# A change to a kernel

A Trainium2 kernel in Tile for eight cores. Each change is traced through the code before it is run; then its result is given, and at the end why.

## The inputs

From the reference program:

~~~python
D_MODEL = 1024
BATCH = 1
SEQ = 512
DEPTH = 1
N_HEADS = 8
HEAD_DIM = 128
GDN_WIDTH = N_HEADS * HEAD_DIM
SC_WIDTH = D_MODEL
CONV_W = 3
CHUNK = 64
D_FF = 4 * D_MODEL
LN_EPS = 1e-5
RMS_EPS = 1e-6
L2_EPS = 1e-6
DEEPNORM_ALPHA = (2 * DEPTH) ** 0.25
DEEPNORM_BETA = (8 * DEPTH) ** -0.25
IN_SPLITS = (3 * GDN_WIDTH,
             GDN_WIDTH,
             2 * N_HEADS,
             2 * N_HEADS,
             SC_WIDTH,
             SC_WIDTH,
             SC_WIDTH,
             D_MODEL,
             D_MODEL)
IN_COLS = sum(IN_SPLITS)
kernel_name = 'hybrid_gdn_shortconv_deepnorm_encoder'
_drawn_inputs = setup_float32
def setup_float32(seed: int = 0) -> dict:
    key = jax.random.key(0)
    ks = jax.random.split(key, 20)
    f32 = jnp.float32
    nrm = lambda k, shape, s: jax.random.normal(k, shape, f32) * s
    x = jax.random.normal(ks[0], (BATCH, SEQ, D_MODEL), f32)
    w_in = nrm(ks[1], (DEPTH, D_MODEL, IN_COLS), D_MODEL ** -0.5)
    conv_qkv = nrm(ks[2], (DEPTH, CONV_W, 3 * GDN_WIDTH), CONV_W ** -0.5)
    a_log = jnp.log(jax.random.uniform(ks[3], (DEPTH, 2, N_HEADS), f32, 1.0, 16.0))
    dt = jnp.exp(jax.random.uniform(ks[4], (DEPTH, 2, N_HEADS), f32,
                                    math_log(1e-3), math_log(1e-1)))
    dt_bias = dt + jnp.log(-jnp.expm1(-dt))
    gdn_norm_w = 1.0 + nrm(ks[5], (DEPTH, HEAD_DIM), 0.02)
    w_o_gdn = nrm(ks[6], (DEPTH, GDN_WIDTH, D_MODEL), GDN_WIDTH ** -0.5)
    conv_sc = nrm(ks[7], (DEPTH, CONV_W, SC_WIDTH), CONV_W ** -0.5)
    w_o_sc = nrm(ks[8], (DEPTH, SC_WIDTH, D_MODEL), SC_WIDTH ** -0.5)
    w_out = nrm(ks[9], (DEPTH, D_MODEL, D_MODEL), DEEPNORM_BETA * D_MODEL ** -0.5)
    ln1_g = 1.0 + nrm(ks[10], (DEPTH, D_MODEL), 0.02)
    ln1_b = nrm(ks[11], (DEPTH, D_MODEL), 0.02)
    w_up = nrm(ks[12], (DEPTH, D_MODEL, D_FF), D_MODEL ** -0.5)
    b_up = nrm(ks[13], (DEPTH, D_FF), 0.02)
    w_down = nrm(ks[14], (DEPTH, D_FF, D_MODEL), DEEPNORM_BETA * D_FF ** -0.5)
    b_down = nrm(ks[15], (DEPTH, D_MODEL), 0.02)
    ln2_g = 1.0 + nrm(ks[16], (DEPTH, D_MODEL), 0.02)
    ln2_b = nrm(ks[17], (DEPTH, D_MODEL), 0.02)
    return {'x': x, 'w_in': w_in, 'conv_qkv': conv_qkv, 'a_log': a_log, 'dt_bias': dt_bias,
            'gdn_norm_w': gdn_norm_w, 'w_o_gdn': w_o_gdn, 'conv_sc': conv_sc, 'w_o_sc': w_o_sc,
            'w_out': w_out, 'ln1_g': ln1_g, 'ln1_b': ln1_b, 'w_up': w_up, 'b_up': b_up,
            'w_down': w_down, 'b_down': b_down, 'ln2_g': ln2_g, 'ln2_b': ln2_b}
def setup_float32(seed=0):
    import zlib
    import numpy as np
    out = dict(_drawn_inputs(seed))
    spreads = {}
    factors = {'gdn_norm_w': 22.599,
     'ln1_g': 2.792,
     'ln1_b': 2.751,
     'b_up': 4.773,
     'b_down': 18.726,
     'ln2_g': 8.122,
     'ln2_b': 8.191}
    for name, (base, spread) in spreads.items():
        noise = np.random.default_rng([zlib.crc32(name.encode()), seed]).standard_normal(out[name].shape)
        drawn = base * np.exp(spread * noise) if base else spread * noise
        out[name] = jnp.asarray(drawn.astype(out[name].dtype))
    for name, factor in factors.items():
        out[name] = (out[name] * factor).astype(out[name].dtype)
    return out
def setup_inputs():
    return {k: jnp.asarray(v).astype(jnp.bfloat16) for k, v in setup_float32(0).items()}
~~~

## The kernel

This version passes the check below.

~~~python
import contextlib
import numpy as np
import ml_dtypes
import concourse.bass as bass
from concourse import mybir
BF = mybir.dt.bfloat16
F32 = mybir.dt.float32
AF = mybir.ActivationFunctionType
OP = mybir.AluOpType
ALPHA = 2.0 ** 0.25
GROUPS = [list(range(8))]
AXES = ("core_a", "core_b", "hbm")
LEVELS = (2, 4, 8, 16, 32, 64)
def input_shard_spec():
    return {
        "w_up": (None, None, AXES),
        "b_up": (None, AXES),
        "w_down": (None, AXES, None),
    }
def _const_table():
    idx = np.arange(128)
    eye = np.eye(128)
    cols = []
    for d in range(2):
        bad = idx[None, :] < idx[:, None] if d == 0 else idx[None, :] > idx[:, None]
        cols.append(np.where(bad, -1e30, 0.0))
    cols.append(1.0 - eye)
    for d in range(2):
        first = (idx % 2) == 0
        near = (idx[:, None] // 2) == (idx[None, :] // 2)
        rows = first if d == 0 else ~first
        cols.append(-1.0 * (near & rows[:, None] & ~rows[None, :]))
    for d in range(2):
        for s in LEVELS:
            low = (idx // s) % 2 == 0
            f = low if d == 0 else ~low
            near = (idx[:, None] // (2 * s)) == (idx[None, :] // (2 * s))
            m = eye - (near & ~f[:, None] & f[None, :])
            cols.append(m[:, f])
    cols.append(((idx[:, None] - idx[None, :]) % 16 == 0) / 1024.0)
    cols.append((idx[:, None] == idx[None, :] // 16) * 1.0)
    return np.concatenate(cols, axis=1).astype(ml_dtypes.bfloat16)
def kernel(tc, ins, outs):
    nc = tc.nc
    V, S, G, PE = nc.vector, nc.scalar, nc.gpsimd, nc.tensor
    tab = nc.inline_tensor(_const_table(), name="tab")
    x = ins["x"][0]
    w_in = ins["w_in"][0]
    out = outs[0][0]
    with contextlib.ExitStack() as st:
        sb = st.enter_context(tc.sbuf_pool(name="sb", bufs=1))
        ps = st.enter_context(tc.psum_pool(name="ps", bufs=1))
        def T(shape, dt=BF, name=None, tag=None, bufs=1):
            if tag is None:
                return sb.tile(shape, dt, name=name)
            return sb.tile(shape, dt, name=name, tag=tag, bufs=bufs)
        cnt = [0]
        def P(tag, dt=F32, bufs=2):
            cnt[0] += 1
            shape = [128, 512] if dt == F32 else [128, 1024]
            return ps.tile(shape, dt, tag=tag, bufs=bufs, name="%s_%d" % (tag, cnt[0]))
        oA = T([128, 8, 64], name="oA")
        scA = T([128, 8, 64], name="scA")
        gA = T([128, 8, 2, 64], name="gA")
        x1A = [T([128, 8, 8, 16], name="x1A%d" % i) for i in range(4)]
        rcv = [T([128, 8, 128], name="rcv%d" % i) for i in range(4)]
        outb = [T([128, 1024], name="outb%d" % i) for i in range(4)]
        dests = [oA, scA, gA, *x1A, *rcv, *outb]
        cc = st.enter_context(
            tc.collective(replica_groups=GROUPS, shared_outs=[t[:] for t in dests], sems=len(dests))
        )
        semof = {id(t): s for t, s in zip(dests, cc.sems)}
        def send(dst, src, dst_ap=None, **kw):
            sem = semof[id(dst)]
            inc = cc.remote_dma_broadcast_einops(dst[:] if dst_ap is None else dst_ap, src, remote_sem=sem, **kw)
            cc.wait_inc(sem, inc, acquire=[dst[:]])
        st.enter_context(tc.manual_schedule())
        wm = T([128, 512], name="wm")
        V.memset(wm[:], 0.0)
        epsln = T([128, 1], F32, name="epsln")
        V.memset(epsln[:], 1e-5)
        warm = T([128, 4], F32, name="warm")
        S.activation(warm[:, 0:1], epsln[:], AF.Softplus)
        vpid = nc.vector.partition_id()
        def spin(p, n, cols=512):
            for _ in range(n):
                PE.matmul(p[:, 0:cols], lhsT=wm[:, 0:128], rhs=wm[:, 0:cols], start=True, stop=True)
        wp = P("pj")
        spin(wp, 6)
        ident = T([128, 128], name="ident")
        G.memset(ident[:], 0.0)
        G.affine_select(out=ident[:], in_=ident[:], compare_op=OP.not_equal, fill=1.0, base=0,
                        pattern=[[-1, 128]], channel_multiplier=1)
        ones32 = T([128, 128], name="ones32")
        G.memset(ones32[:], 1.0)
        tri = []
        for d in range(2):
            t = T([128, 128], name="tri%d" % d)
            sgn = 1 if d == 0 else -1
            G.affine_select(out=t[:], in_=ones32[:], compare_op=OP.is_ge, fill=0.0, base=0,
                            pattern=[[sgn, 128]], channel_multiplier=-sgn)
            tri.append(t)
        rows = T([64, 128], name="rows")
        G.memset(rows[:], 0.0)
        rms1 = T([128, 128], name="rms1")
        G.memset(rms1[:], 1.0 / 128)
        mean1 = T([128, 128], name="mean1")
        G.memset(mean1[:], 1.0 / 1024)
        onec = T([128, 1], name="onec")
        G.memset(onec[:], 1.0)
        epsq = T([128, 1], F32, name="epsq")
        G.memset(epsq[:], 128e-6 * 4e-6)
        ecst = T([128, 2], F32, name="ecst")
        G.memset(ecst[:], float(np.e))
        halfc = T([128, 4], F32, name="halfc")
        G.memset(halfc[:], 0.5)
        xrt = T([128, 4, 1024], name="xrt", tag="xr")
        xr = [xrt[:, i] for i in range(4)]
        for i in range(4):
            nc.sync.dma_start(out=xr[i], in_=x[i * 128:(i + 1) * 128, :])
        wab = T([128, 8, 32], name="wab")
        nc.sync.dma_start(out=wab[:], in_=w_in[:, 4096:4128].rearrange("(k p) c -> p k c", p=128))
        pid = nc.sync.partition_id()
        rowt = T([64, 1024], name="rowt")
        adt = T([128, 2, 16], name="adt")
        S.dma_start(out=adt[:, 0, :], in_=ins["a_log"][0:1].rearrange("o d h -> o (d h)").to_broadcast([128, 16]))
        S.dma_start(out=adt[:, 1, :], in_=ins["dt_bias"][0:1].rearrange("o d h -> o (d h)").to_broadcast([128, 16]))
        S.dma_start(out=rowt[0:9, :], in_=ins["conv_qkv"][0].rearrange("t (g c) -> (t g) c", g=3))
        S.dma_start(out=rowt[32:35, :], in_=ins["conv_sc"][0])
        rowb = T([32, 128], name="rowb")
        def load_w(name, col, width=128, n=1):
            t = T([128, 8, width], name=name, tag="w%d" % width, bufs=7 if width == 128 else 1)
            src = w_in[:, bass.ds(pid * width + col, width)].rearrange("(k p) c -> p k c", p=128)
            for h in range(n):
                ks = slice(h * 8 // n, (h + 1) * 8 // n)
                nc.sync.dma_start(out=t[:, ks, :], in_=src[:, ks, :])
            return t
        wk = load_w("wk", 1024, n=2)
        ctab = T([128, 1664], name="ctab")
        nc.sync.dma_start(out=ctab[:, 0:384], in_=tab[:, 0:384])
        wq = load_w("wq", 0)
        nc.sync.dma_start(out=ctab[:, 384:1664], in_=tab[:, 384:1664])
        wv = load_w("wv", 2048)
        nc.sync.dma_start(out=rowb[0:8, :], in_=ins["ln1_g"][0].rearrange("(k c) -> k c", k=8))
        nc.sync.dma_start(out=rowb[8:16, :], in_=ins["ln1_b"][0].rearrange("(k c) -> k c", k=8))
        nc.sync.dma_start(out=rowb[16:20, :], in_=ins["b_up"][0].rearrange("(f c) -> f c", f=4))
        nc.sync.dma_start(out=rowb[20:21, :], in_=ins["gdn_norm_w"][0:1, :])
        wz = load_w("wz", 3072)
        wg = load_w("wg", 4128 + 3072, 256)
        wscc = load_w("wscc", 4128 + 1024)
        wscx = load_w("wscx", 4128 + 2048)
        wscb = load_w("wscb", 4128)
        rq = T([8, 2, 128], name="rq")
        nc.sync.dma_start(out=rq[:, 0, :], in_=ins["ln1_b"][0].rearrange("(q c) -> q c", q=8))
        nc.sync.dma_start(out=rq[:, 1, :], in_=ins["b_down"][0].rearrange("(q c) -> q c", q=8))
        def load_big(name, src, n, tag=None):
            t = T([128, 8, 1024], name=name, tag=tag)
            v = src.rearrange("(k p) c -> p k c", p=128)
            step = 8 // n
            for i in range(n):
                nc.sync.dma_start(out=t[:, i * step:(i + 1) * step, :], in_=v[:, i * step:(i + 1) * step, :])
            return t
        wosc = load_big("wosc", ins["w_o_sc"][0], 2, tag="wb")
        wog = load_big("wog", ins["w_o_gdn"][0], 2)
        wout = load_big("wout", ins["w_out"][0], 2)
        wup = T([128, 8, 512], name="wup")
        nc.sync.dma_start(out=wup[:], in_=ins["w_up"][0].rearrange("(k p) c -> p k c", p=128))
        wdn = T([128, 4, 1024], name="wdn", tag="xr")
        nc.sync.dma_start(out=wdn[:], in_=ins["w_down"][0].rearrange("(k p) c -> p k c", p=128))
        ln2 = T([128, 2, 128], name="ln2")
        for j, nm in enumerate(("ln2_g", "ln2_b")):
            nc.sync.dma_start(out=ln2[:, j, :], in_=ins[nm][0].rearrange("(q c) -> q c", q=8).unsqueeze(1).to_broadcast([8, 16, 128]))
        big = [ctab[:, d * 128:(d + 1) * 128] for d in range(2)]
        nident = ctab[:, 256:384]
        m1 = [ctab[:, 384 + d * 128:384 + (d + 1) * 128] for d in range(2)]
        lvm = [[ctab[:, 640 + (d * 6 + l) * 64:640 + (d * 6 + l + 1) * 64] for l in range(6)] for d in range(2)]
        def bc(ap, n):
            return ap.unsqueeze(1).to_broadcast([128, n, ap.shape[-1]])
        def bl(ap, n):
            return ap.unsqueeze(2).to_broadcast([128, ap.shape[-1], n])
        def c4(ap):
            return ap.rearrange("p (c t) -> p c t", c=4)
        def mm(o, l, r, a=True, z=True, **kw):
            PE.matmul(o, lhsT=l, rhs=r, start=a, stop=z, **kw)
        def ck(c):
            return slice(c * 128, (c + 1) * 128)
        xT = T([128, 8, 512], name="xT")
        for i in range(4):
            for h, (tag, eng) in enumerate((("z", V.tensor_copy), ("u", S.copy))):
                p = P(tag, BF)
                for k in range(4):
                    PE.transpose(p[:, ck(k)], xr[i][:, ck(h * 4 + k)], ident[:])
                eng(xT[:, h * 4:h * 4 + 4, ck(i)], p[:, 0:512].rearrange("p (k t) -> p k t", k=4))
        pab = P("g")
        for c in range(4):
            for k in range(8):
                mm(pab[:, c * 32:(c + 1) * 32], xT[:, k, ck(c)], wab[:, k, :], k == 0, k == 7)
        adsel = T([128, 2], F32, name="adsel")
        V.tensor_copy(adsel[:].unsqueeze(2), adt[:, 1, :].rearrange("p (d h) -> p d h", d=2)[:, :, bass.ds(vpid, 1)])
        alsel = T([128, 2], F32, name="alsel")
        V.tensor_copy(alsel[:].unsqueeze(2), adt[:, 0, :].rearrange("p (d h) -> p d h", d=2)[:, :, bass.ds(vpid, 1)])
        aexp = T([128, 2], F32, name="aexp")
        G.tensor_tensor(aexp[:], ecst[:], alsel[:], op=OP.pow)
        V.tensor_copy(rows[0:9, :].unsqueeze(1), rowt[0:9, :].rearrange("p (h c) -> p h c", h=8)[:, bass.ds(vpid, 1), :])
        V.tensor_copy(rows[32:35, :].unsqueeze(1), rowt[32:35, :].rearrange("p (h c) -> p h c", h=8)[:, bass.ds(vpid, 1), :])
        abv = pab[:, 0:128].rearrange("p (c y h) -> p y c h", c=4, y=4)
        absel = T([128, 4, 4], F32, name="absel")
        V.tensor_copy(absel[:].unsqueeze(3), abv[:, :, :, bass.ds(vpid, 1)])
        sm = T([128, 4, 8], F32, name="sm")
        av, sp, g8, binv = (sm[:, i, :] for i in range(4))
        V.tensor_tensor(av.rearrange("p (d c) -> p d c", d=2), absel[:, 0:2, :], bl(adsel[:], 4), op=OP.add)
        eb = T([128, 8], F32, name="eb")
        V.tensor_scalar(eb[:].rearrange("p (d c) -> p d c", d=2), absel[:, 2:4, :], -1.0, 80.0, op0=OP.mult, op1=OP.min)
        S.activation(sp, av, AF.Softplus)
        S.activation(eb[:], eb[:], AF.Exp)
        ghi = T([128, 8], name="ghi")
        glo = T([128, 8], name="glo")
        V.scalar_tensor_tensor(g8.rearrange("p (d c) -> p d c", d=2), sp.rearrange("p (d c) -> p d c", d=2), -1.0,
                               bl(aexp[:], 4), op0=OP.mult, op1=OP.mult)
        V.tensor_copy(ghi[:], g8)
        V.tensor_tensor(glo[:], g8, ghi[:], op=OP.subtract)
        prow = P("g", BF)
        PE.transpose(prow[:, 0:64], rows[:], ident[0:64, 0:64])
        cw = T([128, 64], F32, name="cw")
        V.tensor_copy(cw[:], prow[:, 0:64])
        def taps(cols, name, eng=G):
            t = T([128, 3, 128], name=name)
            for j, c in enumerate(cols):
                eng.tensor_scalar(t[:, j, :], ident[:], cw[:, c:c + 1], None, op0=OP.mult)
            return t
        tk = taps((1, 4, 7), "tk", V)
        tq = taps((0, 3, 6), "tq")
        def proj(p, w, ks, off=0):
            for k in ks:
                mm(p[:], w[:, k, off:off + 128], xT[:, k, :], k == 0, k == 7)
        def conv(y, t, src):
            mm(y[:], t[:, 1, :], src[:], True, False)
            mm(y[:, 1:512], t[:, 0, :], src[:, 0:511], False, False)
            mm(y[:, 0:511], t[:, 2, :], src[:, 1:512], False, True)
        def silu2(y, r):
            th = T([128, 512], F32, name=r.name + "t", tag="ct", bufs=2)
            S.activation(th[:], y[:], AF.Tanh, scale=0.5)
            V.scalar_tensor_tensor(r[:], th[:], 1.0, y[:], op0=OP.add, op1=OP.mult)
        env = {}
        kT, qT, vT = (T([128, 512], name=n) for n in ("kT", "qT", "vT"))
        jobs, pending = [], []
        def flush():
            while pending:
                pending.pop(0)()
        def bg(n=1):
            for _ in range(n):
                if not jobs:
                    return
                dep, fn = jobs.pop(0)
                if dep:
                    flush()
                e = fn()
                if e:
                    pending.append(e)
        def add(fn, dep=False):
            jobs.append((dep, fn))
        def add_proj(w, evac, off=0):
            box = {}
            def step(j):
                if j == 0:
                    box["p"] = P("pj")
                proj(box["p"], w, (2 * j, 2 * j + 1), off)
                return (lambda: evac(box["p"])) if j == 3 else None
            return [lambda j=j: step(j) for j in range(4)]
        def raw(name):
            def evac(p):
                env[name] = T([128, 512], name=name, tag="cs", bufs=2)
                S.copy(env[name][:], p[:])
            return evac
        def j_conv(tf, name, r):
            def run():
                y = P("g")
                conv(y, tf(), env[name])
                return lambda: silu2(y, r)
            return run
        def j_tok(srcT, name, scale=None):
            def run():
                p = P("g", BF)
                for c in range(4):
                    PE.transpose(p[:, ck(c)], srcT[:, ck(c)], ident[:])
                def evac():
                    t = env[name] = T([128, 4, 128], name=name)
                    if scale is None:
                        S.copy(t[:], c4(p[:, 0:512]))
                    else:
                        V.tensor_tensor(t[:], c4(p[:, 0:512]), bl(scale(), 128), op=OP.mult)
                return evac
            return run
        def j_keys():
            run = j_tok(kT, "ktok")()
            def evac():
                run()
                srt = env["srt"] = T([128, 4], F32, name="srt")
                G.tensor_tensor(srt[:], ssp[:], halfc[:], op=OP.pow)
                G.tensor_tensor(srt[:], srt[:], halfc[:], op=OP.mult)
                for nm, row in (("ke", 0), ("kd", 1)):
                    env[nm] = []
                    for d in range(2):
                        t = T([128, 4, 128], name="%s%d" % (nm, d))
                        lo = (1 if nm == "ke" else 0) if d == 0 else (0 if nm == "ke" else 1)
                        G.tensor_tensor(t[:, lo:lo + 3], env["ktok"][:, lo:lo + 3], bl(egx[:, row, d * 4 + lo:d * 4 + lo + 3], 128), op=OP.mult)
                        env[nm].append(t)
                dg, dgl = env["dg"], env["dgl"] = [], []
                for d in range(2):
                    t = T([128, 2, 128], name="dgl%d" % d)
                    for i in range(2):
                        G.tensor_scalar(t[:, i, :], ident[:], egx[:, 2, d * 4 + 1 + i:d * 4 + 2 + i], None, op0=OP.mult)
                    dgl.append(t)
                for d in range(2):
                    t = T([128, 4, 128], name="dg%d" % d)
                    lo = 1 - d
                    G.tensor_tensor(t[:, lo:lo + 3], bc(ident[:], 3), bl(egx[:, 0, d * 4 + lo:d * 4 + lo + 3], 128), op=OP.mult)
                    dg.append(t)
            return evac
        def j_att():
            pa = P("g")
            for c in range(4):
                mm(pa[:, ck(c)], kT[:, ck(c)], qT[:, ck(c)])
            def evac():
                env["AT"] = []
                att = T([128, 4, 128], name="att")
                S.copy(att[:], c4(pa[:]))
                for d in range(2):
                    t = T([128, 4, 128], name="AT%d" % d)
                    G.tensor_tensor(t[:], att[:], dti[d][:], op=OP.mult)
                    env["AT"].append(t)
                q2 = env["q2"] = T([128, 512], name="q2")
                S.activation(q2[:], qT[:], AF.Square, scale=0.128)
            return evac
        def e_z(pz):
            zt = T([128, 512], F32, name="zt", tag="ct", bufs=2)
            S.activation(zt[:], pz[:], AF.Tanh, scale=0.5)
            zz = T([128, 512], F32, name="zz", tag="ct", bufs=2)
            S.activation(zz[:], pz[:], AF.Copy, scale=env["nwh"][:])
            zg = env["zg"] = T([128, 512], name="zg")
            G.tensor_scalar(zt[:], zt[:], 1.0, None, op0=OP.add)
            G.tensor_tensor(zg[:], zt[:], zz[:], op=OP.mult)
        def e_scc(p):
            env["scc"] = T([128, 512], name="scc")
            S.copy(env["scc"][:], p[:])
        def e_scx(p):
            env["prod"] = T([128, 512], name="prod")
            V.tensor_tensor(env["prod"][:], p[:], env["scc"][:], op=OP.mult)
            sc_conv()
        def sc_conv():
            prod = env["prod"]
            scy, yl, yr = (T([128, 512], F32, name=n) for n in ("scy", "scyl", "scyr"))
            G.tensor_scalar(scy[:], prod[:], cw[:, 33:34], None, op0=OP.mult)
            G.tensor_scalar(yl[:, 1:512], prod[:, 0:511], cw[:, 32:33], None, op0=OP.mult)
            G.tensor_scalar(yr[:, 0:511], prod[:, 1:512], cw[:, 34:35], None, op0=OP.mult)
            G.tensor_tensor(scy[:, 1:512], scy[:, 1:512], yl[:, 1:512], op=OP.add)
            G.tensor_tensor(scy[:, 0:511], scy[:, 0:511], yr[:, 0:511], op=OP.add)
            env["scy"] = scy
        def e_scb(p):
            scT = T([128, 512], name="scT")
            V.tensor_tensor(scT[:], p[:], env["scy"][:], op=OP.mult)
            send(scA, scT[:], rearrange="R p (g S a) -> S p R (g a)", sizes={"g": 4, "a": 16})
        def e_gate(b):
            def evac(p):
                if b == 0:
                    env["gs"], env["gt"] = T([128, 2, 512], name="gs"), T([128, 2, 512], name="gt")
                gs, gt = env["gs"], env["gt"]
                S.activation(gt[:, b, :], p[:], AF.Tanh, scale=0.5)
                V.tensor_scalar(gs[:, b, :], gt[:, b, :], 0.5, 0.5, op0=OP.mult, op1=OP.add)
                if b:
                    send(gA, gs[:].rearrange("p b t -> p (b t)"), dst_ap=gA[:].rearrange("p r b t -> p r (b t)"),
                         rearrange="R p (g S a) -> S p R (g a)", sizes={"g": 8, "a": 16})
            return evac
        def f_small():
            prow = P("g", BF)
            PE.transpose(prow[:, 0:21], rowb[0:21, :], ident[0:21, 0:21])
            cb = T([128, 21], F32, name="cb")
            V.tensor_copy(cb[:], prow[:, 0:21])
            nwh = T([128, 1], F32, name="nwh")
            V.tensor_scalar(nwh[:], cb[:, 20:21], 0.5, None, op0=OP.mult)
            b1c = T([128, 8], name="b1c")
            V.tensor_copy(b1c[:], cb[:, 8:16])
            xmy = T([128, 8, 64], name="xmy")
            V.tensor_copy(xmy[:].rearrange("p k (g a) -> p (k g) a", g=4).unsqueeze(2),
                          xT[:].rearrange("p k (g s a) -> p (k g) s a", g=4, a=16)[:, :, bass.ds(vpid, 1), :])
            env.update(cb=cb, nwh=nwh, b1c=b1c, xmy=xmy)
            yield
        def j_small():
            for _ in f_small():
                pass
        Q, VV, Z = add_proj(wq, raw("qs")), add_proj(wv, raw("vs_")), add_proj(wz, e_z)
        CC, CX, CB = add_proj(wscc, e_scc), add_proj(wscx, e_scx), add_proj(wscb, e_scb)
        G0, G1 = add_proj(wg, e_gate(0)), add_proj(wg, e_gate(1), 128)
        D = True
        vtok = j_tok(vT, "vs", lambda: env["srt"][:])
        for fn in (*Q, *VV, j_conv(lambda: tq, "qs", qT), j_keys, j_small, Z[0], Z[1], Z[2], Z[3], j_conv(lambda: tv, "vs_", vT), G0[0],
                   j_att, G0[1], G0[2], G0[3], j_tok(qT, "qtok"), vtok, G1[0], G1[1], G1[2], G1[3], *CC, *CX, *CB):
            add(fn)
        kp = P("pj")
        proj(kp, wk, range(8))
        ks = T([128, 512], name="ks", tag="cs", bufs=2)
        S.copy(ks[:], kp[:])
        zf = [[T([128, 4, 128], name="zf%d_%d" % (d, l), tag="zf%d" % (d * 6 + l)) for l in range(6)] for d in range(2)]
        def zinit(ls, eng):
            for l in ls:
                for d in range(2):
                    eng.tensor_copy(zf[d][l][:], bc(ident[:], 4))
        zinit((0, 1), V)
        pgc = P("u")
        for d in range(2):
            mm(pgc[:, d * 4:d * 4 + 4], tri[d][:], ghi[:, d * 4:d * 4 + 4], True, False)
            mm(pgc[:, d * 4:d * 4 + 4], tri[d][:], glo[:, d * 4:d * 4 + 4], False, True)
        mm(pgc[:, 8:16], ones32[:], ghi[:], True, False)
        mm(pgc[:, 8:16], ones32[:], glo[:], False, True)
        gex = T([128, 3, 8], F32, name="gex")
        ngc = T([128, 8], F32, name="ngc")
        V.tensor_scalar(ngc[:], pgc[:, 0:8], -1.0, None, op0=OP.mult)
        V.tensor_copy(gex[:, 0, :], pgc[:, 0:8])
        V.tensor_copy(gex[:, 2, :], pgc[:, 8:16])
        V.tensor_tensor(gex[:, 1, :], gex[:, 2, :], gex[:, 0, :], op=OP.subtract)
        V.tensor_scalar(binv, eb[:], 1.0, None, op0=OP.add)
        egx = T([128, 3, 8], F32, name="egx")
        S.activation(egx[:], gex[:], AF.Exp)
        dti = []
        tv = taps((2, 5, 8), "tv", V)
        zinit((2, 3), V)
        def decay_mm(d):
            p = P("z")
            for c in range(4):
                n = d * 4 + c
                mm(p[:, ck(c)], ghi[:, n:n + 1].to_broadcast([128, 128]), tri[d][:], True, False)
                mm(p[:, ck(c)], glo[:, n:n + 1].to_broadcast([128, 128]), tri[d][:], False, False)
                mm(p[:, ck(c)], ident[:], big[d], False, True)
            return p
        def decay_exp(d, p, cs):
            if not cs[0]:
                dti.append(T([128, 4, 128], name="dti%d" % d))
            for c in cs:
                S.activation(dti[d][:, c, :], p[:, ck(c)], AF.Exp, bias=ngc[:, d * 4 + c:d * 4 + c + 1])
        pd0 = decay_mm(0)
        yk = P("g")
        conv(yk, tk, ks)
        pd1 = decay_mm(1)
        silu2(yk, kT)
        decay_exp(0, pd0, (0, 1, 2, 3))
        ksq = T([128, 512], name="ksq")
        V.tensor_tensor(ksq[:], kT[:], kT[:], op=OP.mult)
        decay_exp(1, pd1, (0, 1, 2, 3))
        bg(2)
        pg = P("g")
        for c in range(4):
            mm(pg[:, ck(c)], kT[:, ck(c)], kT[:, ck(c)])
        pss = P("u")
        for c in range(4):
            mm(pss[:, c:c + 1], ksq[:, ck(c)], onec[:])
        N, U, Tm, nm_ = [], [], [], []
        for d in range(2):
            N.append(T([128, 4, 128], name="N%d" % d, tag="N%d" % d))
            nm_.append(T([128, 4, 128], name="Nm%d" % d, tag="Nm%d" % d))
            Tm.append(T([128, 4, 128], name="Tm%d" % d, tag="Tm%d" % d))
            U.append(T([128, 4, 128], name="U%d" % d))
        ssp = T([128, 4], F32, name="ssp")
        V.tensor_scalar(ssp[:], pss[:, 0:4], 4e-6, None, op0=OP.add)
        ai = T([128, 8], F32, name="ai")
        V.tensor_tensor(ai[:].rearrange("p (d c) -> p d c", d=2), binv.rearrange("p (d c) -> p d c", d=2),
                        bc(ssp[:], 2), op=OP.mult)
        aa = T([128, 8], F32, name="aa")
        V.reciprocal(aa[:], ai[:])
        flush()
        def nmat(d):
            for c in range(4):
                V.scalar_tensor_tensor(N[d][:, c, :], pg[:, ck(c)], aa[:, d * 4 + c:d * 4 + c + 1], dti[d][:, c, :],
                                       op0=OP.mult, op1=OP.mult)
            V.tensor_tensor(nm_[d][:], N[d][:], bc(m1[d], 4), op=OP.mult)
            G.affine_select(out=N[d][:], in_=N[d][:], compare_op=OP.not_equal, fill=1.0, base=0,
                            pattern=[[0, 4], [-1, 128]], channel_multiplier=1)
            p = P("u")
            mm(c4(p[:]), ident[:], bc(ident[:], 4), True, False)
            bg(2 if d == 0 else 0)
            for c in range(4):
                mm(p[:, ck(c)], nm_[d][:, c, :], ident[:], False, c == 3)
            S.copy(Tm[d][:], c4(p[:]))
        nmat(0)
        bg(2)
        nmat(1)
        for d in range(2):
            V.tensor_tensor(U[d][:], nm_[d][:], bc(ident[:], 4), op=OP.add)
        zinit((4, 5), G)
        def half(ap, s, hf):
            return ap.rearrange("p c (q two s) -> p c q two s", two=2, s=s)[:, :, :, hf, :]
        def half1(ap, s, hf):
            return ap.rearrange("p (q two s) -> p q two s", two=2, s=s)[:, :, hf, :]
        FH = [(0, 1), (1, 0)]
        FILL = ((2, 3), (2, 2), (2, 3), (2, 2), (2, 2), (2, 2))
        for l, s in enumerate(LEVELS):
            pz, pu = [], []
            for d in range(2):
                F, H = FH[d]
                p = P("z")
                for c in range(4):
                    mm(p[:, c * 64:(c + 1) * 64], N[d][:, c, :], half1(Tm[d][:, c, :], s, F))
                pz.append(p)
            for d in range(2):
                F, H = FH[d]
                V.tensor_tensor(half(zf[d][l][:], s, F), pz[d][:, 0:256].rearrange("p (c q s) -> p c q s", c=4, s=s),
                                bc(lvm[d][l], 4).rearrange("p c (q s) -> p c q s", s=s), op=OP.mult)
            flush()
            bg(FILL[l][0])
            for d in range(2):
                F, H = FH[d]
                z = zf[d][l]
                p = P("u")
                if s < 64:
                    for c in range(4):
                        mm(p[:, 256 + c * 64:256 + (c + 1) * 64], U[d][:, c, :], half1(z[:, c, :], s, F))
                for c in range(4):
                    mm(p[:, c * 64:(c + 1) * 64], z[:, c, :], half1(U[d][:, c, :], s, H))
                pu.append(p)
            for d in range(2):
                F, H = FH[d]
                if s < 64:
                    (S.copy if d == 0 else V.tensor_copy)(half(Tm[d][:], s, F), pu[d][:, 256:512].rearrange("p (c q s) -> p c q s", c=4, s=s))
            for d in range(2):
                F, H = FH[d]
                S.copy(half(U[d][:], s, H), pu[d][:, 0:256].rearrange("p (c q s) -> p c q s", c=4, s=s))
            bg(FILL[l][1])
        na = T([128, 8], F32, name="na")
        V.tensor_scalar(na[:], aa[:], -1.0, None, op0=OP.mult)
        S.activation(warm[:, 1:2], env["gs"][:, 1, 0:1], AF.Abs_reciprocal_sqrt, bias=epsln[:])
        ke, kd, dg, dgl, AT, qtok, vs, q2 = (env[n] for n in ("ke", "kd", "dg", "dgl", "AT", "qtok", "vs", "q2"))
        un, wn, pw, pn = [], [], [], []
        LO = [1, 0]
        for d in range(2):
            p = P("z")
            for c in range(4):
                mm(p[:, ck(c)], U[d][:, c, :], vs[:, c, :])
            pn.append(p)
            p = P("g")
            for c in range(LO[d], LO[d] + 3):
                mm(p[:, ck(c)], U[d][:, c, :], ke[d][:, c, :])
            pw.append(p)
            un.append(T([128, 4, 128], name="un%d" % d, tag="Tm%d" % d))
            wn.append(T([128, 4, 128], name="wn%d" % d, tag="N%d" % d))
        V.tensor_tensor(un[0][:], c4(pn[0][:]), bl(aa[:, 0:4], 128), op=OP.mult)
        for c in range(3):
            S.activation(wn[1][:, c, :], pw[1][:, ck(c)], AF.Copy, scale=na[:, 4 + c:5 + c])
        V.tensor_tensor(wn[0][:, 1:4], c4(pw[0][:])[:, 1:4], bl(na[:, 1:4], 128), op=OP.mult)
        V.tensor_tensor(un[1][:], c4(pn[1][:]), bl(aa[:, 4:8], 128), op=OP.mult)
        bg(2)
        order = [[0, 1, 2, 3], [3, 2, 1, 0]]
        SS = [{}, {}]
        MT = []
        def state(d, i):
            c = order[d][i]
            p = P("z")
            mm(p[:, 0:128], kd[d][:, c, :], un[d][:, c, :], True, i == 0)
            if i:
                mm(p[:, 0:128], MT[d][:, c - 1, :], SS[d][c][:], False, True)
            s_ = T([128, 128], name="S%d_%d" % (d, i))
            (S.copy if d == 0 else V.tensor_copy)(s_[:], p[:, 0:128])
            SS[d][order[d][i + 1]] = s_
        def trans(d):
            p = P("u")
            for c in (1, 2):
                mm(p[:, ck(c)], ident[:], dgl[d][:, c - 1, :], True, False)
                mm(p[:, ck(c)], wn[d][:, c, :], kd[d][:, c, :], False, True)
            m = T([128, 2, 128], name="MT%d" % d)
            (V.tensor_copy if d == 0 else S.copy)(m[:], c4(p[:])[:, 1:3])
            MT.append(m)
        PT = []
        def reads(d):
            p = P("g")
            lo = LO[d]
            for c in range(lo, lo + 3):
                mm(p[:, ck(c)], qtok[:, c, :], dg[d][:, c, :], True, False)
                mm(p[:, ck(c)], wn[d][:, c, :], AT[d][:, c, :], False, True)
            t = T([128, 512], name="PT%d" % d)
            S.copy(t[:, lo * 128:lo * 128 + 384], p[:, lo * 128:lo * 128 + 384])
            PT.append(t)
        state(0, 0)
        trans(0)
        bg(1)
        state(1, 0)
        trans(1)
        flush()
        reads(0)
        state(0, 1)
        reads(1)
        state(1, 1)
        po = [P("u"), P("u")]
        for h in range(2):
            mm(po[h][:, 0:256], wm[:, 0:128], wm[:, 0:256])
        for c in range(4):
            for d in range(2):
                mm(po[c // 2][:, ck(c % 2)], un[d][:, c, :], AT[d][:, c, :], False, False, skip_group_check=True)
        state(0, 2)
        state(1, 2)
        bg(2)
        for c, d in ((1, 0), (2, 1), (1, 1), (2, 0), (0, 1), (3, 0)):
            mm(po[c // 2][:, ck(c % 2)], SS[d][c][:], PT[d][:, ck(c)], False, False, skip_group_check=True)
        zg = env["zg"]
        cb, b1c, xmy = env["cb"], env["b1c"], env["xmy"]
        o2 = T([128, 512], name="o2", tag="zf0")
        rs = T([128, 512], name="rs", tag="zf1")
        og = T([128, 512], name="og", tag="zf2")
        oT = T([128, 512], name="oT", tag="zf3")
        hs = [slice(0, 256), slice(256, 512)]
        prs = [P("z"), P("z")]
        for h in range(2):
            mm(prs[h][:, 0:256], rms1[:], q2[:, hs[h]], True, False)
        for h in range(2):
            S.activation(o2[:, hs[h]], po[h][:, 0:256], AF.Square)
            V.tensor_tensor(og[:, hs[1 - h]], po[1 - h][:, 0:256], zg[:, hs[1 - h]], op=OP.mult)
        for h in range(2):
            mm(prs[h][:, 0:256], rms1[:], o2[:, hs[h]], False, True)
            S.activation(rs[:, hs[h]], prs[h][:, 0:256], AF.Abs_reciprocal_sqrt, bias=epsq[:])
            V.tensor_tensor(oT[:, hs[h]], og[:, hs[h]], rs[:, hs[h]], op=OP.mult)
        send(oA, oT[:], rearrange="R p (g S a) -> S p R (g a)", sizes={"g": 4, "a": 16})
        while jobs:
            bg(1)
        flush()
        xpad = T([128, 4, 8, 2, 16], name="xpad", tag="w128", bufs=7)
        G.memset(xpad[:], 0.0)
        rowq = T([8, 128], F32, name="rowq")
        V.scalar_tensor_tensor(rowq[:], rq[:, 0, :], ALPHA, rq[:, 1, :], op0=OP.mult, op1=OP.add)
        sel8 = T([8, 128], F32, name="sel8")
        V.tensor_copy(sel8[:], ctab[0:8, 1536:1664])
        avg8 = T([128, 128], F32, name="avg8")
        V.tensor_copy(avg8[:], ctab[:, 1408:1536])
        dga = T([128, 8, 128], name="dga", tag="w128", bufs=7)
        for k in range(8):
            G.tensor_scalar(dga[:, k, :], ident[:], cb[:, k:k + 1], ALPHA, op0=OP.mult, op1=OP.mult)
        gAv = gA[:].rearrange("p r b f -> p (r b f)")
        def yhalf(w, act, h, tag):
            p = P(tag)
            for f in range(4):
                ff = h * 4 + f
                for k in range(8):
                    PE.matmul(p[:, f * 64:(f + 1) * 64], lhsT=w[:, k, ff * 128:(ff + 1) * 128], rhs=act[:, k, :], start=k == 0, stop=k == 7)
            return p
        ybg = T([128, 512], name="ybg")
        pbu = P("u")
        for f in range(4):
            for k in range(8):
                PE.matmul(pbu[:, f:f + 1], lhsT=wup[:, k, f * 128:(f + 1) * 128], rhs=b1c[:, k:k + 1], start=k == 0, stop=k == 7)
        bup = T([128, 4], F32, name="bup")
        V.tensor_tensor(bup[:], pbu[:, 0:4], cb[:, 16:20], op=OP.add)
        for k in range(8):
            if k % 2:
                V.tensor_scalar(wup[:, k, :], wup[:, k, :], cb[:, k:k + 1], None, op0=OP.mult)
            else:
                S.activation(wup[:, k, :], wup[:, k, :], AF.Copy, scale=cb[:, k:k + 1])
        for h in range(2):
            p = yhalf(wosc, scA, h, "z")
            V.tensor_tensor(ybg[:, h * 256:(h + 1) * 256], p[:, 0:256], gAv[:, 512 + h * 256:512 + (h + 1) * 256], op=OP.mult)
        mix = T([128, 512], name="mix", tag="zf4")
        mixf = T([128, 512], name="mixf", tag="zf5")
        for h in range(2):
            sl = slice(h * 256, (h + 1) * 256)
            p = yhalf(wog, oA, h, "pj")
            V.tensor_tensor(mixf[:, sl], p[:, 0:256], gAv[:, sl], op=OP.mult)
            V.tensor_tensor(mix[:, sl], mixf[:, sl], ybg[:, sl], op=OP.add)
        px1 = [P("g"), P("g")]
        for h in range(2):
            PE.matmul(px1[h][:, 0:256], lhsT=wm[:, 0:128], rhs=xmy[:, 0:4, :].rearrange("p k t -> p (k t)"), start=True, stop=True)
        for kh in range(2):
            for ff in range(8):
                for k in range(kh * 4, kh * 4 + 4):
                    PE.matmul(px1[ff // 4][:, (ff % 4) * 64:(ff % 4 + 1) * 64], lhsT=wout[:, k, ff * 128:(ff + 1) * 128],
                              rhs=mix[:, k * 64:(k + 1) * 64], start=False, stop=k == 7 and ff % 4 == 3, skip_group_check=True)
        x1b = T([128, 8, 64], name="x1b", tag="zf9")
        x1q = T([128, 8, 64], name="x1q", tag="zf10")
        for h in range(2):
            sl = slice(h * 4, (h + 1) * 4)
            V.scalar_tensor_tensor(x1b[:, sl, :], xmy[:, sl, :], ALPHA, px1[h][:, 0:256].rearrange("p (f t) -> p f t", f=4),
                                   op0=OP.mult, op1=OP.add)
            S.activation(x1q[:, sl, :], x1b[:, sl, :], AF.Square)
        pst = P("u")
        for k in range(8):
            PE.matmul(pst[:, 0:64], lhsT=mean1[:], rhs=x1b[:, k, :], start=k == 0, stop=k == 7)
        pst2 = P("u")
        for k in range(8):
            PE.matmul(pst2[:, 0:64], lhsT=mean1[:], rhs=x1q[:, k, :], start=k == 0, stop=k == 7)
        musq = T([128, 64], F32, name="musq")
        S.activation(musq[:], pst[:, 0:64], AF.Square)
        var = T([128, 64], F32, name="var")
        V.tensor_tensor(var[:], pst2[:, 0:64], musq[:], op=OP.subtract)
        rstd = T([128, 64], F32, name="rstd")
        S.activation(rstd[:], var[:], AF.Abs_reciprocal_sqrt, bias=epsln[:])
        x1c = T([128, 4, 8, 16], name="x1c", tag="zf7")
        x1n = T([128, 4, 8, 16], name="x1n", tag="zf8")
        for h in range(2):
            V.tensor_tensor(x1c[:, 2 * h:2 * h + 2], x1b[:, :, h * 32:(h + 1) * 32].rearrange("p k (g a) -> p g k a", g=2),
                            pst[:, h * 32:(h + 1) * 32].rearrange("p (g a) -> p g a", g=2).unsqueeze(2).to_broadcast([128, 2, 8, 16]),
                            op=OP.subtract)
        for g in range(4):
            V.tensor_tensor(x1n[:, g], x1c[:, g], bc(rstd[:, g * 16:(g + 1) * 16], 8), op=OP.mult)
            send(x1A[g], x1n[:, g].rearrange("p k t -> p (k t)"), dst_ap=x1A[g][:].rearrange("p r k t -> p r (k t)"),
                 repeat="R p f -> S p R f")
        xs = []
        for g in range(4):
            p = P("z" if g < 2 else "u")
            mm(p[:, 0:128], sel8[:], rowq[:], True, False)
            for j in range(2):
                dst = xpad[:, g].rearrange("p (m j) s a -> p j m s a", j=2)[:, j, :, j, :]
                src = x1n[:, g].rearrange("p (m j) a -> p j m a", j=2)[:, j]
                if j:
                    G.tensor_copy(dst, src)
                else:
                    S.copy(dst, src)
            for m in range(4):
                for j in range(2):
                    mm(p[m * 32:(m + 1) * 32, 0:128], xpad[:, g, 2 * m + j].rearrange("p s a -> p (s a)"),
                       dga[:, 2 * m + j, :], False, False, tile_position=(0, m * 32), skip_group_check=True)
            xs.append(p)
        hTs, pts, sts = {}, {}, {}
        def up(g):
            hTs[g] = hT = T([128, 4, 128], name="hT%d" % g, tag="w128", bufs=7)
            hr = T([128, 4, 128], name="hr%d" % g, tag="w128", bufs=7)
            for e in range(2):
                p = P("pj")
                for f in (2 * e, 2 * e + 1):
                    for k in range(8):
                        mm(p[:, (f % 2) * 128:(f % 2 + 1) * 128].rearrange("p (r t) -> p r t", r=8),
                           wup[:, k, f * 128:(f + 1) * 128], x1A[g][:, :, k, :], k == 0, k == 7)
                for f in (2 * e, 2 * e + 1):
                    S.activation(hr[:, f, :], p[:, (f % 2) * 128:(f % 2 + 1) * 128], AF.Relu, bias=bup[:, f:f + 1])
                V.tensor_tensor(hT[:, 2 * e:2 * e + 2, :], hr[:, 2 * e:2 * e + 2, :], hr[:, 2 * e:2 * e + 2, :], op=OP.mult)
        def down(g, c):
            if c == 0:
                pts[g] = T([128, 1024], name="part%d" % g, tag="xrp", bufs=2)
            p = P("g")
            for f in range(4):
                mm(p[:], hTs[g][:, f, :], wdn[:, f, c * 512:(c + 1) * 512], f == 0, f == 3)
            (S.copy if c == 0 else V.tensor_copy)(pts[g][:, c * 512:(c + 1) * 512], p[:])
            if c:
                send(rcv[g], pts[g][:], rearrange="R (S a) (q c) -> S (q a) R c", sizes={"a": 16, "q": 8})
        def last_a(g):
            px = xs[g][:, 0:128]
            for r in range(8):
                mm(px, ident[:], rcv[g][:, r, :], False, r == 7)
            s1 = T([128, 2], F32, name="s1_%d" % g)
            V.tensor_reduce(s1[:, 0:1], px, axis=mybir.AxisListType.X, op=OP.add)
            s2 = T([128, 1], F32, name="s2_%d" % g)
            sq = T([128, 128], F32, name="sq%d" % g, tag="sq", bufs=2)
            S.activation(sq[:], px, AF.Square, accum_out=s2[:])
            sts[g] = [s1, s2]
        def last_b(g):
            s1, s2 = sts[g]
            pm = xs[g][:, 256:258]
            mm(pm[:, 0:1], avg8[:], s1[:, 0:1])
            mm(pm[:, 1:2], avg8[:], s2[:])
            m_ = T([128, 2], F32, name="mean_%d" % g)
            V.tensor_copy(m_[:], pm)
            v_ = T([128, 1], F32, name="var_%d" % g)
            V.scalar_tensor_tensor(v_[:], m_[:, 0:1], m_[:, 0:1], m_[:, 1:2], op0=OP.mult, op1=OP.subtract)
            r_ = T([128, 1], F32, name="rstd_%d" % g)
            S.activation(r_[:], v_[:], AF.Abs_reciprocal_sqrt, scale=-1.0, bias=epsln[:])
            sts[g] += [m_, r_]
        def last_c(g):
            _, _, m_, r_ = sts[g]
            x2c = T([128, 128], F32, name="x2c_%d" % g, tag="x2c", bufs=2)
            V.scalar_tensor_tensor(x2c[:], xs[g][:, 0:128], m_[:, 0:1], ln2[:, 0, :], op0=OP.subtract, op1=OP.mult)
            fin = T([128, 128], name="fin%d" % g)
            V.scalar_tensor_tensor(fin[:], x2c[:], r_[:], ln2[:, 1, :], op0=OP.mult, op1=OP.add)
            send(outb[g], fin[:], repeat="R (q a) c -> S (R a) (q c)", sizes={"q": 8, "a": 16})
            nc.sync.dma_start(out=out[g * 128:(g + 1) * 128, :], in_=outb[g][:])
        up(0)
        up(1)
        down(0, 0)
        down(0, 1)
        up(2)
        down(1, 0)
        down(1, 1)
        up(3)
        last_a(0)
        down(2, 0)
        last_b(0)
        down(2, 1)
        last_c(0)
        last_a(1)
        down(3, 0)
        last_b(1)
        down(3, 1)
        last_c(1)
        last_a(2)
        last_b(2)
        last_c(2)
        last_a(3)
        last_b(3)
        last_c(3)
~~~

## The check

Each version is built for the chip and then run in the instruction-level simulator with its race detector on. The run must end, and the outputs must be finite and agree with the reference within bounds. A version can fail by a data race, a semaphore race, a deadlock, NaN or inf, wrong values, a read of memory that it has not written, or a refusal by the build. The simulator fills memory that was never written with NaN and refuses most reads of bytes that still belong to an earlier tile. Tile gives a tile its slot at its first write; tiles of one tag take their slots in the order in which the code first writes them, while other ready work may be reordered; a deadlock over slots is found when the kernel is built.

## Change 1, to the kernel above

~~~diff
--- before.py
+++ after.py
@@ -238,7 +238,7 @@
             mm(y[:, 1:512], t[:, 0, :], src[:, 0:511], False, False)
             mm(y[:, 0:511], t[:, 2, :], src[:, 1:512], False, True)
         def silu2(y, r):
-            th = T([128, 512], F32, name=r.name + "t", tag="ct", bufs=2)
+            th = T([128, 512], F32, name=r.name + "t", tag="ct", bufs=4)
             S.activation(th[:], y[:], AF.Tanh, scale=0.5)
             V.scalar_tensor_tensor(r[:], th[:], 1.0, y[:], op0=OP.add, op1=OP.mult)
         env = {}
@@ -333,29 +333,25 @@
                 S.activation(q2[:], qT[:], AF.Square, scale=0.128)
             return evac
         def e_z(pz):
-            zt = T([128, 512], F32, name="zt", tag="ct", bufs=2)
+            zt = T([128, 512], F32, name="zt", tag="ct", bufs=4)
             S.activation(zt[:], pz[:], AF.Tanh, scale=0.5)
-            zz = T([128, 512], F32, name="zz", tag="ct", bufs=2)
+            zz = T([128, 512], F32, name="zz", tag="ct", bufs=4)
             S.activation(zz[:], pz[:], AF.Copy, scale=env["nwh"][:])
             zg = env["zg"] = T([128, 512], name="zg")
-            G.tensor_scalar(zt[:], zt[:], 1.0, None, op0=OP.add)
-            G.tensor_tensor(zg[:], zt[:], zz[:], op=OP.mult)
+            V.scalar_tensor_tensor(zg[:], zt[:], 1.0, zz[:], op0=OP.add, op1=OP.mult)
         def e_scc(p):
             env["scc"] = T([128, 512], name="scc")
             S.copy(env["scc"][:], p[:])
         def e_scx(p):
             env["prod"] = T([128, 512], name="prod")
             V.tensor_tensor(env["prod"][:], p[:], env["scc"][:], op=OP.mult)
-            sc_conv()
-        def sc_conv():
-            prod = env["prod"]
-            scy, yl, yr = (T([128, 512], F32, name=n) for n in ("scy", "scyl", "scyr"))
-            G.tensor_scalar(scy[:], prod[:], cw[:, 33:34], None, op0=OP.mult)
-            G.tensor_scalar(yl[:, 1:512], prod[:, 0:511], cw[:, 32:33], None, op0=OP.mult)
-            G.tensor_scalar(yr[:, 0:511], prod[:, 1:512], cw[:, 34:35], None, op0=OP.mult)
-            G.tensor_tensor(scy[:, 1:512], scy[:, 1:512], yl[:, 1:512], op=OP.add)
-            G.tensor_tensor(scy[:, 0:511], scy[:, 0:511], yr[:, 0:511], op=OP.add)
-            env["scy"] = scy
+        def j_csc():
+            y = P("g")
+            conv(y, env["tsc"], env["prod"])
+            def evac():
+                env["scy"] = T([128, 512], F32, name="scy", tag="ct", bufs=4)
+                S.copy(env["scy"][:], y[:])
+            return evac
         def e_scb(p):
             scT = T([128, 512], name="scT")
             V.tensor_tensor(scT[:], p[:], env["scy"][:], op=OP.mult)
@@ -393,8 +389,8 @@
         G0, G1 = add_proj(wg, e_gate(0)), add_proj(wg, e_gate(1), 128)
         D = True
         vtok = j_tok(vT, "vs", lambda: env["srt"][:])
-        for fn in (*Q, *VV, j_conv(lambda: tq, "qs", qT), j_keys, j_small, Z[0], Z[1], Z[2], Z[3], j_conv(lambda: tv, "vs_", vT), G0[0],
-                   j_att, G0[1], G0[2], G0[3], j_tok(qT, "qtok"), vtok, G1[0], G1[1], G1[2], G1[3], *CC, *CX, *CB):
+        for fn in (*Q, *VV, j_conv(lambda: tq, "qs", qT), j_keys, Z[0], Z[1], Z[2], Z[3], j_small, j_conv(lambda: tv, "vs_", vT), G0[0],
+                   j_att, G0[1], G0[2], G0[3], j_tok(qT, "qtok"), vtok, G1[0], G1[1], G1[2], G1[3], *CC, *CX, CB[0], CB[1], j_csc, CB[2], CB[3]):
             add(fn)
         kp = P("pj")
         proj(kp, wk, range(8))
@@ -466,6 +462,7 @@
                         bc(ssp[:], 2), op=OP.mult)
         aa = T([128, 8], F32, name="aa")
         V.reciprocal(aa[:], ai[:])
+        bg(2)
         flush()
         def nmat(d):
             for c in range(4):
@@ -491,7 +488,7 @@
         def half1(ap, s, hf):
             return ap.rearrange("p (q two s) -> p q two s", two=2, s=s)[:, :, hf, :]
         FH = [(0, 1), (1, 0)]
-        FILL = ((2, 3), (2, 2), (2, 3), (2, 2), (2, 2), (2, 2))
+        FILL = ((2, 2), (2, 3), (2, 3), (2, 2), (2, 2), (2, 2))
         for l, s in enumerate(LEVELS):
             pz, pu = [], []
             for d in range(2):
@@ -524,6 +521,8 @@
                 F, H = FH[d]
                 S.copy(half(U[d][:], s, H), pu[d][:, 0:256].rearrange("p (c q s) -> p c q s", c=4, s=s))
             bg(FILL[l][1])
+            if l == 2:
+                env["tsc"] = taps((32, 33, 34), "tsc")
         na = T([128, 8], F32, name="na")
         V.tensor_scalar(na[:], aa[:], -1.0, None, op0=OP.mult)
         S.activation(warm[:, 1:2], env["gs"][:, 1, 0:1], AF.Abs_reciprocal_sqrt, bias=epsln[:])
~~~

### Trace

**1. The diff, hunk by hunk.**
- `silu2`: `th` keeps tag `ct`, now `bufs=4`.
- `e_z`: `zt` and `zz` use `bufs=4`; two Pool operations become one `V.scalar_tensor_tensor` writing `zg`.
- `e_scx` loses `sc_conv()`. Tiles `scyl` and `scyr` go. New job `j_csc` runs a PE convolution into a `g` bank and copies it to `scy` (tag `ct`).
- Job list: `j_small` moves behind `Z[3]`; `j_csc` goes between `CB[1]` and `CB[2]`.
- A new `bg(2)` before the first `flush()`; `FILL[0]` (2,3)→(2,2) and `FILL[1]` (2,2)→(2,3).
- `env["tsc"]` is built after level 2.

**2. Numbering the jobs.** Q 1-4, VV 5-8, q-conv 9, keys 10, Z 11-14, small 15, v-conv 16, G0[0] 17, att 18, G0[1..3] 19-21, qtok 22, vtok 23, G1 24-27, CC 28-31, CX 32-35, CB0 36, CB1 37, csc 38, CB2 39, CB3 40.
All have `dep=False`, so evacuations appear only at explicit `flush()` calls.
- After `decay_exp(1, ...)`: 1,2. New call: 3,4, then flush (qs).
- `nmat(0)`: 5,6; the next `bg(2)`: 7,8; `nmat(1)`: none.
- l=0: flush (vs_), 9,10, then 11,12.
- l=1: flush (silu q, keys), 13,14, then 15,16,17.
- l=2: flush (e_z, silu v), 18,19, then 20,21,22, then `tsc`.
- l=3: flush (att, gate 0, qtok), 23,24, then 25,26.
- l=4: flush (vtok), 27,28, then 29,30.
- l=5: flush (gate 1), 31,32, then 33,34.
- After `un`/`wn`: 35,36. `bg(1)`: 37. Flush (e_scc, e_scx). `bg(2)` after `state(1, 2)`: 38,39. The while loop: 40, then flush (csc copy, e_scb).

**3. Does `e_z` meet a missing `env["nwh"]`?** `Z[3]` is job 14 and puts `e_z` in `pending`. Job 15 sets `nwh` in the following `bg(3)` of the same level, and no flush lies between them. The flush of l=2 then finds `nwh`. Outside job 15 itself, `cb`, `b1c` and `xmy` are read only after the level loop. Closed.

**4. Other names moved earlier.** Job 9 needs `env["qs"]`, made by the flush after job 4. Job 16 needs `vs_`, made at l=0. `j_att` needs `qT`, written at the l=1 flush before job 18. `vtok` transposes `vT`, written at l=2, and its evacuation at l=4 reads `srt` from l=1. `ssp` and `egx` exist before the loop. `env["gs"]` for `warm` is complete at l=5. `j_csc` needs `tsc` (l=2) and `prod` (the flush before job 38); `e_scc` is queued ahead of `e_scx`, so `scc` exists too. `e_scb` follows the csc copy in the last flush, so `scy` exists.

**5. The `g` banks, two slots.** Jobs 9 and 10 take one each and both are evacuated at the l=1 flush. Jobs 15 and 16 follow. `prow` is read inside job 15; job 16's bank is read at l=2. Jobs 18 and 22 are evacuated at l=3, and 23 at l=4. Then come the two `pw`, `reads(0)`, `reads(1)`, csc and two `px1`. csc reuses the `reads(0)` bank after its copy into `PT`; `px1[1]` follows the csc copy. Every reuse comes after the earlier reader in the code.

**6. The `pj` banks, two slots: does CB0 come too early?** G0 (17) follows VV's evacuation, G1 (24) follows `e_z`, CC (28) follows gate 0, CX (32) follows gate 1. CB0 (36) needs CC's slot, but CC3 is job 31, after the l=5 flush, so `e_scc` is emitted only at the flush after `trans(1)`. CB0's matmul is therefore written before the last reader of its slot.
On strictly ordered queues this would stop. PE would wait at CB0 for `S.copy(env["scc"][:], p[:])`, while ACT would stand at the copy of `state(0, 0)`, whose matmul is behind CB0.

**7. Following step 6 to its dependencies.** `e_scc` depends on CC3's matmul, which precedes CB0, and on the fresh tile `scc`. It needs nothing from CB0, from `state`, or from any tile waiting for a `pj` slot. The only closing edge of the cycle would be program order on ACT or PE. The check's rule fixes the order of first writes within a tag and allows other ready work to be reordered, so the ready copy can be placed ahead.
The unchanged code has a comparable case. By its own counts, l=0 `bg(3)` ran q-conv, keys and `j_small`, three `g` tiles on two slots. `prow` needed one of the two banks, and the readers of both were emitted at the l=1 flush; the Vector operation of `silu2` stands there behind `V.tensor_copy(cb[:], prow[:, 0:21])` on the same Vector engine. That version passes, so a first write placed ahead of the readers that free its slot need not stop the build. The dependency graph of the new version is acyclic; a residual risk stays, since how the builder picks among ready work is not printed.

**8. `ct` slots.** First writes: th(k), th(q), zt, zz, th(v), scy. With four slots, th(v) reuses th(k) and scy reuses th(q). Both earlier readers, the Vector operations in `silu2`, are far earlier. `zz` no longer competes with a live tile. Closed.

**9. The new Vector operation.** `(zt + 1) * zz` is the same arithmetic as the removed pair. Both inputs are fp32 SBUF tiles over 128 partitions starting at partition 0, the immediate is a scalar, and the output is bf16 SBUF. The Trainium skill's warning about two Vector inputs in different quadrants does not apply. Removing Pool's in-place write to `zt` leaves no other user of it.

**10. The convolution's values.** `rows[32:35]` holds the three `conv_sc` taps, so `cw` columns 32, 33, 34 are taps 0, 1, 2. `conv` puts tap 1 over all 512 columns, tap 0 on `src[:, 0:511]` into `y[:, 1:512]`, and tap 2 on `src[:, 1:512]` into `y[:, 0:511]`. This is what `scy`, `yl` and `yr` computed. The diagonal in `taps` is bf16, but the taps were bf16 already, so nothing is rounded; sums are fp32.

**11. PSUM flags and engines.** The first matmul covers the full bank with `start=True` and the others accumulate. The PSUM page says that the first clears the bits over its whole 2 KiB bank, and the bank is csc's alone. `po` is open at the time in `u` banks, so its bits stay. Pool writes `tsc` from SBUF operands only; ACT reads the PSUM result.

**12. Space and sends.** `ct` gains 4096 bytes per partition and `tsc` 768, while `scy`, `scyl`, `scyr` return 6144, so SBUF use falls. `gA` is still sent first, then `oA`, then `scA`; no `wait_inc` changes.

**13. Forecast.** The riskiest new access is CB0's first write into CC's `pj` bank, a possible build-time slot deadlock. It is closed by `e_scc` depending on nothing after CB0 and by ready work being free to move. Names, values and the other slots all close. The forecast is a pass, with deadlock as the remaining alternative.

Verdict before the run: it passes the check (chance of passing: 85 in 100).

### Result

The version deadlocked.

~~~text
concourse.bass_interp.DeadlockException: Deadlock detected!
Tile pj_63_882 (needed by I-883, InstMatmult from kernel.py::184) is waiting for a slot of tag 'pj' of pool 'ps' (bufs=2); all of that tag's slots are held by pj_51_783, pj_56_830.
If the tiles on a line above must be live at the same time, raise bufs= for their tag or give some of them another tag.
Core 0, ins I-884, InstMatmult from kernel.py::184 deadlocked waiting for instruction I-883, InstMatmult from kernel.py::184 to start in instruction I-884
Core 0, ins I-886, InstMatmult from kernel.py::184 deadlocked waiting for instruction I-884, InstMatmult from kernel.py::184 to start in instruction I-886
Core 0, ins I-888, InstTensorCopy from kernel.py::559 deadlocked waiting for instruction I-886, InstMatmult from kernel.py::184 to complete in instruction I-888
Core 0, ins I-895, InstTensorCopy from kernel.py::567 deadlocked waiting for instruction I-891, InstMatmult from kernel.py::184 to complete in instruction I-895
Core 0, ins I-895, InstTensorCopy from kernel.py::567 deadlocked waiting for instruction I-893, InstMatmult from concourse/ker
~~~

## Trying a fix

Step 6 found it: `pj_63_882` is CB's tile and I-883 job 36's first matmul; `pj_51_783` is CC, `pj_56_830` CX. Line 559 is the copy in `state(0, 0)`. Step 7's escape was not granted. The repair must write `e_scc` before job 36; a `flush()` does.

~~~diff
--- before.py
+++ after.py
@@ -546,4 +546,5 @@
         V.tensor_tensor(wn[0][:, 1:4], c4(pw[0][:])[:, 1:4], bl(na[:, 1:4], 128), op=OP.mult)
         V.tensor_tensor(un[1][:], c4(pn[1][:]), bl(aa[:, 4:8], 128), op=OP.mult)
+        flush()
         bg(2)
         order = [[0, 1, 2, 3], [3, 2, 1, 0]]
~~~

The added `flush()` finds only `e_scc` pending, whose matmuls end with job 31, so CC's slot is released before CB0. Job 35 then queues `e_scx`, which still runs at the later flush, before csc. Recounting `pj`, `g`, `cs` and `ct` in strict program order finds every other reuse behind its earlier reader. No tile or byte is added. The remaining risk is a value or race fault hidden by the build-time deadlock, which looks small. Chance of passing: 91 in 100.

The patched version passed the check.

The run confirms that the added `flush()` clears the slot deadlock and that no further fault shows in the check; the patched version was not run on a chip. The patch cures the fault. "The repair must write `e_scc` before job 36" is too strong: it is enough that the copy in `e_scc` stands behind nothing that waits for CB0, as with a `flush()` between job 36 and `state(0, 0)`. It keeps every part of the change and gives up only the freedom to emit the `scc` copy later.

## Why change 1 failed

The rule, from the message, is that a third tile of a tag with two slots waits until one of them is freed. In the passing kernel the `bg(2)` after `un` and `wn` ran only jobs 33 and 34, and `CB[0]`, job 36, came after the flush behind `trans(1)`. The added `bg(2)`, with `FILL[0]` down one and `FILL[1]` up one, runs jobs two ahead and takes that protection away.

On a chip. The build stops while the instructions are being ordered, so no program exists and nothing reaches a chip.

The trace in hindsight. Step 6 found the right place and cycle; step 7 dismissed it. It assumed that "the ready copy can be placed ahead" because the check lets ready work move. Permission to move is no promise that this copy moves past the blocked ScalarE work, and `st.enter_context(tc.manual_schedule())` was never weighed. Step 7 called the dependency graph "acyclic" without counting program order on PE, and the message shows that order in force: I-886 waits for I-884 to start. Step 13 carried the same assumption into its forecast when it called the slot deadlock "closed".

Step 7's count of three `g` tiles in the passing kernel's `bg(3)` is right, and that kernel does pass. There, however, the ScalarE copy that frees the keys bank stands behind nothing that waits for `prow`, while here the copy in `e_scc` stands behind the copy of `state(0, 0)`, whose matmul is behind CB0.

Jobs 28, 32 and 36 open three `pj` tiles. Comparing where job 36 runs in the passing kernel and in the changed one would have shown that the change removed the ordering. The patched version restores it with one `flush()`, and it passes. The deciding counts in steps 2 and 6 hold on recount.

To carry over. When a change moves background jobs earlier, number them against the flushes again and check that each tile's reader is written before the tile that needs its slot. Where it is not, as with `prow` in the passing kernel, the build may still succeed, but under `tc.manual_schedule()` only if a reader that frees one of the slots does not itself wait for work behind the blocked write. Do not close a slot cycle on the bare permission that ready work may be reordered.
